# A change to a kernel

A Trainium2 kernel in Tile. Each change is traced through the code before it is run; then its result is given, and at the end why.

## The inputs

From the reference program:

~~~python
D_MODEL = 1024
BATCH = 1
SEQ = 512
DEPTH = 1
CHUNK = 64
CONV_WIDTH = 31
CONV_DIM = D_MODEL
RWKV_DIM = D_MODEL
RWKV_HEAD = 64
RWKV_HEADS = RWKV_DIM // RWKV_HEAD
DECAY_LORA = 64
AAA_LORA = 64
GATE_LORA = 128
D_FF = 4 * D_MODEL
N_BRANCH = 2
RMS_EPS = 1e-6
LN_EPS = 1e-5
GN_EPS = 64e-5
RWKV_COLS = 3 * RWKV_DIM + DECAY_LORA + AAA_LORA + GATE_LORA
IN_COLS = 2 * CONV_DIM + RWKV_COLS + N_BRANCH * D_MODEL
kernel_name = 'hybrid_conformer_rwkv7_adaln_block'
_first_inputs = setup_inputs
_narrow_inputs = setup_inputs
~~~

The reference program's inputs, by name, type and shape:

~~~text
x: float32 [1, 512, 1024]
c: float32 [1, 1024]
w_ada: float32 [1, 1024, 6144]
b_ada: float32 [1, 6144]
g_norm1: float32 [1, 1024]
w_in: float32 [1, 1024, 7424]
conv_w: float32 [1, 31, 1024]
conv_b: float32 [1, 1024]
conv_ln_g: float32 [1, 1024]
conv_ln_b: float32 [1, 1024]
w_conv_pw: float32 [1, 1024, 1024]
b_conv_pw: float32 [1, 1024]
rwkv_mix: float32 [1, 3328]
rwkv_w0: float32 [1, 1024]
rwkv_w2: float32 [1, 64, 1024]
rwkv_a0: float32 [1, 1024]
rwkv_a2: float32 [1, 64, 1024]
rwkv_g2: float32 [1, 128, 1024]
rwkv_k_k: float32 [1, 1024]
rwkv_k_a: float32 [1, 1024]
rwkv_r_k: float32 [1, 16, 64]
rwkv_gn_g: float32 [1, 1024]
rwkv_gn_b: float32 [1, 1024]
w_rwkv_o: float32 [1, 1024, 1024]
w_out: float32 [1, 1024, 1024]
g_norm2: float32 [1, 1024]
w_ff1: float32 [1, 1024, 4096]
w_ff2: float32 [1, 4096, 1024]
g_final: float32 [1024]
~~~

## The kernel

This version passes the check below.

~~~python
from contextlib import ExitStack
import concourse.bass as bass
import concourse.tile as tile
from concourse import mybir
from concourse._compat import with_exitstack
F32 = mybir.dt.float32
F32R = mybir.dt.float32r
AF = mybir.ActivationFunctionType
ALU = mybir.AluOpType
AX = mybir.AxisListType
PSUM = bass.MemoryType.PSUM
P = 128
T = 512
D = 1024
KC = 8
C = 64
NCH = 8
TAPS = 31
WINDOWS = ("ccg|gg", "ccg|gg", "ccg|ggg", "gggg|gg")
PAD = TAPS - 1
KAPPA = 0.6065306597126334
VEC = {}
_n = 0
for _name, _w in (
    ("c", 8), ("b_ada", 48), ("g_norm1", 8), ("conv_b", 8), ("ln_g", 8), ("ln_b", 8), ("b_pw", 8),
    ("mix", 26), ("w0", 8), ("a0", 8), ("k_k", 8), ("k_a", 8), ("r_k", 8), ("gn_g", 8), ("gn_b", 8),
    ("g_norm2", 8), ("g_final", 8), ("conv_w", 8 * TAPS),
):
    VEC[_name] = (_n, _w)
    _n += _w
NVEC = _n
CST = {}
_n = 0
for _name, _w in (("e4", 512), ("ident", 128), ("gmask", 128), ("blk", 128), ("blk32", 32)):
    CST[_name] = (_n, _w)
    _n += _w
NCST = _n
@with_exitstack
def tile_block(ctx: ExitStack, tc: tile.TileContext, xT, vec, cst, x0, w_ada, w_in, w2a2, g2w,
               w_pw, w_o, w_out, w_ff1, w_ff2, out, dbg=None):
    nc = tc.nc
    sb = ctx.enter_context(tc.tile_pool(name="sb", bufs=1))
    pools = {}
    ps = ctx.enter_context(tc.tile_pool(name="ps", bufs=1, space=PSUM))
    dve, act, pool, pe = nc.vector, nc.scalar, nc.gpsimd, nc.tensor
    cnt = [0]
    def nm(s):
        cnt[0] += 1
        return f"{s}{cnt[0]}"
    A2 = {"BK", "Pt", "s4", "X", "tm", "TT", "kk", "co", "w2t"}
    def t2k(shape=(P, T), dt=F32, tag="t2k", bufs=9):
        home = sb if tag == "t2k" else pools["A2" if tag in A2 else "A"]
        return home.tile(list(shape), dt, name=nm(tag), tag=tag, bufs=bufs)
    def b8(dt=F32, shape=(P, 4, T)):
        return sb.tile(list(shape), dt, name=nm("b8"), tag="b8", bufs=4)
    def g8(dt=F32, shape=(P, 4, T)):
        return pools["B"].tile(list(shape), dt, name=nm("g8"), tag="g8", bufs=8)
    def psum(tag, bufs, shape=(P, T)):
        return ps.tile(list(shape), F32, name=nm(tag), tag=tag, bufs=bufs)
    def pmisc(shape=(P, T)):
        return psum("misc", 3, shape)
    vt = sb.tile([P, NVEC], F32, name="vt")
    ct = sb.tile([P, NCST], F32, name="ct")
    def V(name, j=0, w=1):
        o = VEC[name][0] + j
        return vt[:, o:o + w]
    def K(name):
        o, w = CST[name]
        return ct[:, o:o + w]
    ident, gmask, blk, blk32 = (K(n) for n in ("ident", "gmask", "blk", "blk32"))
    ones = sb.tile([P, P], F32, name="ones")
    pool.memset(ones, 1.0)
    cmask = sb.tile([P, T], F32, name="cmask")
    pool.memset(cmask, 1.0)
    pool.memset(cmask.rearrange("p (c t) -> p c t", t=C)[:, :, 0:1], 0.0)
    e4 = K("e4").rearrange("p (q c) -> p q c", c=P)
    cols = sb.tile([P, 136], F32, name="cols")
    ada = cols[:, 0:48]
    mix1 = cols[:, 48:74]
    ka1 = cols[:, 74:82]
    G1 = cols[:, 82:90]
    G2 = cols[:, 90:98]
    eps = cols[:, 98:101]
    csil = cols[:, 104:112]
    for i, e in enumerate((1e-6, 1e-5, 64e-5)):
        pool.memset(eps[:, i:i + 1], e)
    def ada_sum(m, half, pieces, alloc, by_pe=()):
        c0 = m * D + half * 512
        acc = sb.tile([P, 512], F32, name=nm("asum"), tag="asum", bufs=2)
        kc, first, rest = 0, True, []
        for n in pieces:
            wa = alloc(n)
            nc.sync.dma_start(wa, w_ada[kc * P:(kc + n) * P, c0:c0 + 512].rearrange("(k p) c -> p k c", p=P))
            for i in range(n):
                if kc in by_pe:
                    rest.append((wa[:, i, :], csil[:, kc:kc + 1]))
                elif first:
                    dve.tensor_scalar(acc, wa[:, i, :], csil[:, kc:kc + 1], None, ALU.mult)
                    first = False
                else:
                    dve.scalar_tensor_tensor(acc, wa[:, i, :], csil[:, kc:kc + 1], acc, ALU.mult, ALU.add)
                kc += 1
        return rest + [(acc, ones[:, 0:1])]
    def ada_col(m, sums):
        pc = psum("misc", 3, (P, 8))
        for half in range(2):
            for j in range(4):
                o = pc[:, half * 4 + j:half * 4 + j + 1]
                for i, (w, col) in enumerate(sums[half]):
                    pe.matmul(o, w[:, j * P:(j + 1) * P], col, start=i == 0, stop=i == len(sums[half]) - 1)
        dve.tensor_tensor(ada[:, m * 8:m * 8 + 8], pc, V("b_ada", m * 8, 8), ALU.add)
    def ada_part(m, pieces, alloc):
        ada_col(m, [ada_sum(m, half, pieces, alloc) for half in range(2)])
    def rms_sum(src, ssum, kc, eng):
        if kc == 0:
            act.activation(ssum, src, AF.Square)
        else:
            sq = sb.tile([P, T], F32, name=nm("nsq"), tag="nsq", bufs=2)
            act.activation(sq, src, AF.Square)
            eng.tensor_tensor(ssum, ssum, sq, ALU.add)
    def bcast_rows(dst, rows):
        for q in range(4):
            pe.matmul(dst[:, q * P:(q + 1) * P], e4[:, q, :], rows, start=True, stop=True)
    def rms_finish(ssum, ei, ps_alloc=pmisc):
        pq = ps_alloc((P, P))
        ssum = ssum if isinstance(ssum, list) else [ssum]
        for q in range(4):
            for i, sm in enumerate(ssum):
                pe.matmul(pq[32 * q:32 * q + 32, :], ones[:, 0:32], sm[:, q * P:(q + 1) * P], start=i == 0,
                          stop=i == len(ssum) - 1, tile_position=(0, 32 * q))
        rt = sb.tile([P, P], F32, name=nm("nrm"), tag="nrm", bufs=1)
        act.activation(rt, pq, AF.Sqrt, scale=1.0 / D, bias=eps[:, ei:ei + 1])
        dve.reciprocal(rt, rt)
        pr = ps_alloc((P, T))
        bcast_rows(pr, rt)
        return pr
    def pair(al=None):
        t = [(al or b8)(F32R) for _ in range(2)]
        return lambda kc: t[kc // 4][:, kc % 4, :]
    last, last_low = [None], [None]
    def wload(src, r0, c0, keep=None, eng=None):
        raw = (keep or sb).tile([P, KC, P], F32, name=nm("raw"), tag="kraw" if keep else "raw", bufs=4 if keep else 2)
        nc.sync.dma_start(raw, src[r0:r0 + D, c0:c0 + P].rearrange("(k p) c -> p k c", p=P))
        wH = sb.tile([P, KC, P], F32R, name=nm("wH"), tag="wH", bufs=2)
        wL = sb.tile([P, KC, P], F32R, name=nm("wL"), tag="wL", bufs=2)
        act.copy(wH, raw)
        i = (eng or pool).tensor_tensor(wL, raw, wH, ALU.subtract)
        if not eng:
            last_low[0] = i
        return wH, wL, raw
    def wmul(w, aH, aL):
        wH, wL, raw = w
        acc = psum("mm", 2)
        for kc in range(KC):
            pe.matmul(acc, wH[:, kc, :], aH(kc), start=kc == 0, stop=False)
            pe.matmul(acc, wH[:, kc, :], aL(kc), start=False, stop=False)
            last[0] = pe.matmul(acc, wL[:, kc, :], aH(kc), start=False, stop=kc == KC - 1)
        return acc
    def dense(src, r0, c0, aH, aL):
        return wmul(wload(src, r0, c0), aH, aL)
    def after_dense():
        return tc.issue_after(last[0].ins)
    def shift_col(dst, raw, col):
        with tc.issue_after(last_low[0].ins):
            pool.tensor_tensor(raw, raw, col.unsqueeze(2).to_broadcast([P, KC, P]), ALU.mult)
        red = t2k((P, P))
        dve.reduce_sum(red, raw.rearrange("p k c -> p c k"), AX.X)
        with after_dense():
            pe.matmul(dst, red, ones[:, 0:1], start=True, stop=True)
    def w_in_block(c0):
        return dense(w_in, 0, c0, hH, hL)
    def shifted(acc, dst, j):
        act.activation(dst, acc, AF.Copy, scale=mix1[:, j:j + 1])
        dve.scalar_tensor_tensor(dst[:, 1:T], acc[:, 0:T - 1], V("mix", j), dst[:, 1:T], ALU.mult, ALU.add)
    st0 = ExitStack()
    start = st0.enter_context(tc.tile_pool(name="start", bufs=1))
    nc.sync.dma_start(vt, vec)
    xt = [start.tile([P, 4, T], F32, name=nm("xb"), tag="xb", bufs=2) for i in range(2)]
    for i in range(4):
        nc.sync.dma_start(xt[i // 2][:, i % 2 * 2:i % 2 * 2 + 2, :], xT[i * 256:(i + 1) * 256].rearrange("(k p) t -> p k t", p=P))
    act.activation(csil, V("c", 0, 8), AF.Silu)
    x0f = lambda kc: xt[kc // 4][:, kc % 4, :]
    wan = lambda n: start.tile([P, n, 512], F32, name=nm("wa"), tag="wa", bufs=4)
    ssum = t2k()
    for kc in range(KC):
        rms_sum(x0f(kc), ssum, kc, dve)
    a0 = ada_sum(1, 0, (4, 4), wan, (5,))
    nc.sync.dma_start(ct[:, 0:512], cst[:, 0:512])
    pr = rms_finish(ssum, 0)
    rs = t2k()
    act.copy(rs, pr)
    for kc in range(KC):
        pool.tensor_tensor(x0f(kc), x0f(kc), rs, ALU.mult)
    a1 = ada_sum(1, 1, (4, 2, 2), wan, ())
    ada_col(1, [a0, a1])
    dve.scalar_tensor_tensor(G1, ada[:, 8:16], 1.0, V("g_norm1", 0, 8), ALU.add, ALU.mult)
    early = [D, 0, D + P, P]
    ew = [wload(w_in, 0, c0, start, eng) for c0, eng in zip(early[:2], (dve, pool))]
    gal = lambda dt: start.tile([P, 4, T], dt, name=nm("g8"), tag="g8", bufs=4)
    gH, gL = pair(gal), pair(gal)
    for kc in range(KC):
        act.activation(gH(kc), x0f(kc), AF.Copy, scale=G1[:, kc:kc + 1])
        dve.scalar_tensor_tensor(gL(kc), x0f(kc), G1[:, kc:kc + 1], gH(kc), ALU.mult, ALU.subtract)
    dve.tensor_scalar(mix1, V("mix", 0, 26), -1.0, 1.0, ALU.mult, ALU.add)
    dve.tensor_scalar(ka1, V("k_a", 0, 8), -1.0, 1.0, ALU.mult, ALU.add)
    eacc, zs = [], {}
    def early_mul(i):
        if i % 2:
            zs[i // 2] = sb.tile([P, PAD + T], F32, name=nm("z"), tag="z", bufs=3)
            pool.memset(zs[i // 2][:, 0:PAD], 0.0)
            ea = zs[i // 2][:, PAD:]
        else:
            ea = start.tile([P, T], F32, name=nm("ea"), tag="ea", bufs=2)
        act.copy(ea, wmul(ew[i], gH, gL))
        eacc.append(ea)
    early_mul(0)
    early_mul(1)
    ew += [wload(w_in, 0, c0, start) for c0 in early[2:]]
    ada_part(0, (4, 4), wan)
    early_mul(2)
    early_mul(3)
    nc.sync.dma_start(ct[:, 512:], cst[:, 512:])
    hH, hL = pair(), pair()
    for kc in range(KC):
        t = t2k()
        dve.tensor_scalar(t, x0f(kc), G1[:, kc:kc + 1], ada[:, kc:kc + 1], ALU.mult, ALU.add)
        act.copy(hH(kc), t)
        dve.tensor_tensor(hL(kc), t, hH(kc), ALU.subtract)
    R0 = 2 * D
    xwa = t2k()
    sgx = sb.tile([P, T], F32, name="sgx")
    shifted(w_in_block(R0 + 3 * D), xwa, 24)
    act.activation(xwa[0:64, :], xwa[0:64, :], AF.Tanh)
    XW, XA = (sb.tile([P, T], F32R, name=n) for n in ("XW", "XA"))
    low = t2k()
    act.copy(XW[0:64], xwa[0:64])
    act.copy(XA[64:128], xwa[64:128])
    dve.tensor_tensor(low[0:64], xwa[0:64], XW[0:64], ALU.subtract)
    dve.tensor_tensor(low[64:128], xwa[64:128], XA[64:128], ALU.subtract)
    act.copy(XW[64:128], low[0:64])
    act.copy(XA[0:64], low[64:128])
    shifted(w_in_block(R0 + 3 * D + P), sgx, 25)
    act.activation(sgx, sgx, AF.Sigmoid)
    pcol = psum("misc", 3, (P, 4))
    for i in range(4):
        shift_col(pcol[:, i:i + 1], ew[i][2], ada[:, 0:8])
    ecol = cols[:, 112:116]
    act.copy(ecol, pcol)
    for p in range(2):
        act.activation(eacc[2 * p], eacc[2 * p], AF.Sigmoid, bias=ecol[:, 2 * p:2 * p + 1])
        za = eacc[2 * p + 1]
        dve.scalar_tensor_tensor(za, za, ecol[:, 2 * p + 1:2 * p + 2], eacc[2 * p], ALU.add, ALU.mult)
    st0.close()
    csum = sb.tile([P, T], F32, name="csum")
    dram = ctx.enter_context(tc.tile_pool(name="dram", bufs=1, space=bass.MemoryType.DRAM))
    conv_d = [dram.tile([P, T], F32, name=f"conv{j}", tag=f"conv{j}") for j in range(KC)]
    def conv_in(p):
        acc_b = w_in_block(D + p * P)
        sz = t2k(tag="cv", bufs=2)
        act.activation(sz, acc_b, AF.Sigmoid)
        z = sb.tile([P, PAD + T], F32, name=nm("z"), tag="z", bufs=3)
        pool.memset(z[:, 0:PAD], 0.0)
        acc_a = w_in_block(p * P)
        dve.tensor_tensor(z[:, PAD:], acc_a, sz, ALU.mult)
        return z
    def conv_taps(p, z):
        w = lambda j: V("conv_w", p * TAPS + j)
        o = csum if p == 0 else t2k(tag="co", bufs=1)
        act.activation(o, z[:, 0:T], AF.Identity, scale=w(0), bias=V("conv_b", p))
        for j in range(1, TAPS):
            dve.scalar_tensor_tensor(o, z[:, j:j + T], w(j), o, ALU.mult, ALU.add)
        nc.sync.dma_start(conv_d[p], o)
        if p:
            (dve if p == 7 else pool).tensor_tensor(csum, csum, o, ALU.add)
    NB = 2
    yo_d = [dram.tile([P, T], F32, name=f"yo{j}", tag=f"yo{j}") for j in range(KC)]
    vb_d = [dram.tile([P, T], F32, name=f"vb{j}", tag=f"vb{j}") for j in range(KC)]
    def r3(ap):
        return ap.rearrange("p (c t) -> p c t", t=C)
    def atile(tag, shape, bufs=1):
        return pools["A2" if tag in A2 else "A"].tile(list(shape), F32, name=nm(tag), tag=tag, bufs=bufs)
    class Grp:
        pass
    def group_k(g):
        G = Grp()
        blocks = [g * NB + b for b in range(NB)]
        G.k, G.a, G.sg, G.vb = [], [], [], []
        pss = pmisc((P, NB, P))
        for b, p in enumerate(blocks):
            k = t2k(tag="kk", bufs=2)
            shifted(w_in_block(R0 + D + p * P), k, 8 + p)
            G.k.append(k)
            w2t = pools["A2"].tile([P, 2, P], F32, name=nm("w2t"), tag="w2t", bufs=1)
            nc.sync.dma_start(w2t, w2a2[:, :, p * P:(p + 1) * P])
            w2H = pools["A2"].tile([P, 2, P], F32R, name=nm("w2H"), tag="w2H", bufs=1)
            w2L = pools["A2"].tile([P, P], F32R, name=nm("w2L"), tag="w2L", bufs=1)
            act.copy(w2H, w2t)
            for i in range(2):
                o = slice(64 * i, 64 * i + 64)
                pool.tensor_tensor(w2L[o], w2t[o, i], w2H[o, i], ALU.subtract)
            with after_dense():
                pw, pa = pmisc(), pmisc()
                for i, (dst, X) in enumerate(((pw, XW), (pa, XA))):
                    o = slice(64 * i, 64 * i + 64)
                    pe.matmul(dst, w2H[:, i], X, start=True, stop=False)
                    pe.matmul(dst, w2L[o], X[o], start=False, stop=True)
            sg = t2k()
            act.activation(sg, pw, AF.Sigmoid, bias=V("w0", p))
            a = t2k()
            act.activation(a, pa, AF.Sigmoid, bias=V("a0", p))
            G.sg.append(sg)
            G.a.append(a)
        for b, p in enumerate(blocks):
            sq = t2k()
            act.activation(sq, G.k[b], AF.Square, scale=V("k_k", p))
            with after_dense():
                for q in range(4):
                    pe.matmul(pss[32 * q:32 * q + 32, b, :], blk32, sq[:, q * P:(q + 1) * P], start=True, stop=True,
                              tile_position=(0, 32 * q))
        rn = t2k((P, NB, P), tag="rn", bufs=1)
        G.sqrt = act.activation(rn, pss, AF.Sqrt)
        dve.tensor_scalar(rn, rn, 1e-12, None, ALU.max)
        dve.reciprocal(rn, rn)
        G.rn = rn
        return G
    def group_prep(g, G):
        blocks = [g * NB + b for b in range(NB)]
        G.AR = atile("AR", (P, NB, NCH, 2 * C))
        G.UV = atile("UV", (P, NB, NCH, 2, C))
        G.bkT = atile("bkT", (P, NB, NCH, 2, C))
        G.G = atile("G", (P, NB, 2, NCH, P))
        G.PC = atile("PC", (P, NB, NCH), 2)
        Pts, Pis, BKs, kps = [], [], [], []
        for b, p in enumerate(blocks):
            cum = G.sg[b]
            dve.tensor_tensor_scan(cum, cmask, cum, 0.0, ALU.mult, ALU.add)
            Pt = atile("Pt", (P, NCH, C + 1), 2)
            pool.memset(Pt[:, :, 0:1], 1.0)
            with tc.issue_after(G.sqrt.ins):
                act.activation(Pt[:, :, 1:], r3(cum), AF.Exp, scale=-KAPPA)
            pool.tensor_copy(G.PC[:, b, :], Pt[:, :, C])
            Pi = t2k()
            with tc.issue_after(G.sqrt.ins):
                act.activation(Pi, cum, AF.Exp, scale=KAPPA)
            Pts.append(Pt)
            Pis.append(Pi)
        def decay_k(b, p):
            k, a = G.k[b], G.a[b]
            prn = pmisc()
            with after_dense():
                bcast_rows(prn, G.rn[:, b, :])
            kkn = t2k()
            dve.scalar_tensor_tensor(kkn, k, V("k_k", p), prn, ALU.mult, ALU.mult)
            dve.scalar_tensor_tensor(G.AR[:, b, :, 0:C], r3(kkn), -1.0, Pts[b][:, :, 0:C], ALU.mult, ALU.mult)
            BK = atile("BK", (P, NCH, 3 * C), 2)
            pool.tensor_tensor(kkn, kkn, a, ALU.mult)
            dve.tensor_tensor(BK[:, :, C:2 * C], r3(kkn), r3(Pis[b]), ALU.mult)
            act.activation(a, a, AF.Identity, scale=V("k_a", p), bias=ka1[:, p:p + 1])
            kp = t2k()
            pool.tensor_tensor(kp, k, a, ALU.mult)
            dve.tensor_tensor(BK[:, :, 0:C], r3(kp), r3(Pis[b]), ALU.mult)
            act.copy(BK[64:128, :, 2 * C:3 * C], BK[64:128, :, 0:C])
            BKs.append(BK)
            kps.append(kp)
        def load_r(b, p):
            r = t2k()
            shifted(w_in_block(R0 + p * P), r, p)
            return r
        def mul_r(b, p, r):
            dve.tensor_tensor(G.AR[:, b, :, C:2 * C], r3(r), Pts[b][:, :, 1:], ALU.mult)
            dve.scalar_tensor_tensor(r, r, V("r_k", p), kps[b], ALU.mult, ALU.mult)
        def load_v(b, p):
            v = t2k()
            shifted(w_in_block(R0 + 2 * D + p * P), v, 16 + p)
            return v
        def products(b, p, r, v):
            BK = BKs[b]
            for cq in range(2):
                pt = pmisc((P, 4, 2, C))
                for i in range(4):
                    pe.transpose(pt[:, i].rearrange("p e t -> p (e t)"), BK[:, cq * 4 + i, 0:2 * C], ident)
                cs = slice(cq * 4, cq * 4 + 4)
                act.copy(G.bkT[:, b, cs, 0, :], pt[:, :, 0, :])
                act.copy(G.bkT[0:64, b, cs, 1, :], pt[64:128, :, 1, :])
                act.copy(G.bkT[64:128, b, cs, 1, :], pt[0:64, :, 1, :])
            for e in range(2):
                for cq in range(2):
                    pg = pmisc((P, 4, P))
                    for i in range(4):
                        c = cq * 4 + i
                        pe.matmul(pg[:, i, :], BK[64 * e:64 * e + 64, c, C * e:C * e + 2 * C],
                                  G.AR[64 * e:64 * e + 64, b, c, :], start=True, stop=True)
                    dve.tensor_tensor(G.G[:, b, e, cq * 4:cq * 4 + 4, :], pg,
                                      gmask.unsqueeze(1).to_broadcast([P, 4, P]), ALU.mult)
            pb = pmisc()
            pe.matmul(pb, blk, r, start=True, stop=True)
            vb = t2k()
            dve.tensor_tensor(vb, pb, v, ALU.mult)
            nc.sync.dma_start(vb_d[g * NB + b], vb)
            pv = pmisc((P, 4, 2, C))
            for i in range(4):
                pe.transpose(pv[:, i].rearrange("p e t -> p (e t)"), v[:, i * P:(i + 1) * P], ident)
            for par in range(2):
                for e in range(2):
                    act.copy(G.UV[64 * e:64 * e + 64, b, par::2, e, :], pv[64 * par:64 * par + 64, :, e, :])
        rs, vs = [], []
        rs.append(load_r(0, blocks[0]))
        decay_k(0, blocks[0])
        mul_r(0, blocks[0], rs[0])
        vs.append(load_v(0, blocks[0]))
        decay_k(1, blocks[1])
        rs.append(load_r(1, blocks[1]))
        mul_r(1, blocks[1], rs[1])
        with after_dense():
            products(0, blocks[0], rs[0], vs[0])
        vs.append(load_v(1, blocks[1]))
        with after_dense():
            products(1, blocks[1], rs[1], vs[1])
    def group_solve(G):
        U = NB * NCH
        AD = atile("s4", (P, 2, NB, NCH, 32), 2)
        for q in range(4):
            d, e = q % 2, 1 - q // 2
            for h in range(2):
                act.copy(AD[32 * q:32 * q + 32, h], G.G[32 * q:32 * q + 32, :, e, :, 32 * d:32 * d + 32])
        AT = atile("s4", (P, 32, 32), 2)
        dve.transpose(AT, AD.rearrange("p h b c t -> p t (h b c)"))
        X = atile("X", (P, 32, 16))
        nc.sync.dma_start(X, x0.rearrange("p (t c) -> p t c", c=16))
        tmp = atile("tm", (P, 144))
        for s in range(31):
            n, w = 31 - s, s // 2 + 1
            tv = tmp[:, 0:n * w].rearrange("p (t c) -> p t c", c=w)
            dve.tensor_tensor(tv, AT[:, s + 1:32, s].unsqueeze(2).to_broadcast([P, n, w]),
                              X[:, s, 0:w].unsqueeze(1).to_broadcast([P, n, w]), ALU.mult)
            dve.tensor_tensor(X[:, s + 1:32, 0:w], X[:, s + 1:32, 0:w], tv, ALU.add)
        Xf = atile("s4", (P, 32, 16, 2), 2)
        act.copy(Xf[:, :, :, 0], X)
        dve.stream_shuffle(Xf[:, :, :, 1], X, [(i + 16) % 32 for i in range(32)])
        Xv = Xf.rearrange("p t c h -> p t (c h)")
        T1 = atile("s4", (P, 32, 32), 2)
        dve.transpose(T1.rearrange("p u c -> p c u"), Xv.rearrange("p t c -> p c t"))
        TT = atile("TT", (P, 32, 32))
        G.solved = dve.transpose(TT.rearrange("p u t -> p t u"), Xv)
        for q in range(4):
            d, e = q % 2, 1 - q // 2
            act.copy(G.G[32 * q:32 * q + 32, :, e, :, 32 * d:32 * d + 32],
                     TT[32 * q:32 * q + 32, 0:U, :].rearrange("p (b c) t -> p b c t", b=NB))
        G.T1, G.TT = T1, TT
    def group_solve2(G):
        U = NB * NCH
        T1, TT = G.T1, G.TT
        W = atile("s4", (P, U, 32), 2)
        pw = pmisc((P, U, 32))
        px = pmisc((P, NB, NCH, 32))
        for lo in (0, 64):
            e = 1 - lo // 64
            for u in range(U):
                pe.matmul(pw[lo + 32:lo + 64, u, :], G.G[lo:lo + 32, u // NCH, e, u % NCH, 32:64], T1[lo:lo + 32, u, :],
                          start=True, stop=True, tile_position=(lo, lo + 32))
            act.copy(W[lo + 32:lo + 64], pw[lo + 32:lo + 64])
            for u in range(U):
                pe.matmul(px[lo:lo + 32, u // NCH, u % NCH, :], W[lo + 32:lo + 64, u, :], TT[lo + 32:lo + 64, u, :],
                          start=True, stop=True, tile_position=(lo + 32, lo))
            act.copy(G.G[lo:lo + 32, :, e, :, 32:64], px[lo:lo + 32])
    def group_chain(G):
        Y = atile("Yt", (P, NCH // 2, NB, 2, C))
        S = None
        heads = [(b, e) for b in range(NB) for e in range(2)]
        for c in range(NCH):
            pf = psum("ch", 2, (P, NB, C))
            for b, e in heads:
                lo, ot = 64 * e, 64 * (1 - e)
                if S is not None:
                    pe.matmul(pf[ot:ot + 64, b, :], G.AR[lo:lo + 64, b, c, 0:C], S[lo:lo + 64, b, :],
                              start=True, stop=False)
                pe.matmul(pf[ot:ot + 64, b, :], G.G[lo:lo + 64, b, e, c, 0:C], G.UV[lo:lo + 64, b, c, e, :],
                          start=S is None, stop=True)
            Fs = atile("F", (P, NB, C), 2)
            act.copy(Fs, pf)
            pu = psum("ch", 2, (P, NB, C))
            for b, e in heads:
                ot = 64 * (1 - e)
                pe.matmul(pu[ot:ot + 64, b, :], G.G[ot:ot + 64, b, e, c, 0:C], Fs[ot:ot + 64, b, :],
                          start=True, stop=True)
            act.copy(G.UV[64:128, :, c, 0, :], pu[64:128])
            dve.tensor_copy(G.UV[0:64, :, c, 1, :], pu[0:64])
            if c < NCH - 1:
                pn = psum("ch", 2, (P, NB, C))
                for b, e in heads:
                    lo = 64 * e
                    pe.matmul(pn[lo:lo + 64, b, :], G.bkT[:, b, c, e, :], G.UV[:, b, c, e, :], start=True, stop=True)
                Sn = atile("S", (P, NB, C), 2)
                pcb = G.PC[:, :, c].unsqueeze(2).to_broadcast([P, NB, C])
                if S is None:
                    dve.tensor_tensor(Sn, pn, pcb, ALU.mult)
                else:
                    sp = atile("sp", (P, NB, C))
                    dve.tensor_tensor(sp, pn, S, ALU.add)
                    dve.tensor_tensor(Sn, sp, pcb, ALU.mult)
            if c % 2 == 1:
                py = psum("Y", 1, (P, NB, 2, C))
                for b in range(NB):
                    for cc in (c - 1, c):
                        o = py[64 * (cc % 2):64 * (cc % 2) + 64, b]
                        if cc:
                            pe.matmul(o, G.AR[:, b, cc, C:2 * C], Sd[cc % 3][:, b], start=True, stop=False)
                        for e in range(2):
                            pe.matmul(o[:, e, :], G.G[:, b, e, cc, C:2 * C], G.UV[:, b, cc, e, :], start=not cc, stop=not cc or e == 1)
                act.copy(Y[:, c // 2], py)
            if c < NCH - 1:
                S = Sn
                for e in range(2):
                    act.copy(Sd[(c + 1) % 3][64 * e:64 * e + 64, :, e, :], S[64 * e:64 * e + 64])
        return Y
    def group_post(g, G, Y, keep=False):
        N = NCH * NB
        Yv = Y.rearrange("p c b e i -> p (c b e) i")
        st = atile("st", (P, 4, N))
        dve.reduce_sum(st[:, 0, :], Yv, AX.X)
        dve.tensor_scalar(st[:, 0, :], st[:, 0, :], 1.0 / C, None, ALU.mult)
        dve.tensor_tensor(Yv, Yv, st[:, 0, :].unsqueeze(2).to_broadcast([P, N, C]), ALU.subtract)
        sq = atile("sq", (P, N, C))
        act.activation(sq, Yv, AF.Square)
        dve.reduce_sum(st[:, 1, :], sq, AX.X)
        act.activation(st[:, 2, :], st[:, 1, :], AF.Sqrt, scale=1.0 / C, bias=eps[:, 2:3])
        dve.reciprocal(st[:, 3, :], st[:, 2, :])
        dve.tensor_tensor(Yv, Yv, st[:, 3, :].unsqueeze(2).to_broadcast([P, N, C]), ALU.mult)
        for b in range(NB):
            p = g * NB + b
            o = t2k(tag="vb", bufs=2)
            nc.sync.dma_start(o, vb_d[p])
            G.vb.append(o)
            pt = pmisc()
            for c in range(NCH // 2):
                pe.transpose(pt[:, c * P:(c + 1) * P], Y[:, c, b].rearrange("p e i -> p (e i)"), ident)
            dve.scalar_tensor_tensor(o, pt, V("gn_g", p), o, ALU.mult, ALU.add)
            g2t = pools["A"].tile([P, P], F32, name=nm("g2t"), tag="g2t", bufs=1)
            nc.sync.dma_start(g2t, g2w[:, p * P:(p + 1) * P])
            pg = pmisc()
            pe.matmul(pg, g2t, sgx, start=True, stop=True)
            dve.scalar_tensor_tensor(o, o, V("gn_b", p), pg, ALU.add, ALU.mult)
            if g < 3:
                nc.sync.dma_start(yo_d[p], o)
    stA, stA2 = ExitStack(), ExitStack()
    pools["A"] = stA.enter_context(tc.tile_pool(name="rwkv", bufs=1))
    pools["A2"] = stA2.enter_context(tc.tile_pool(name="rwkv2", bufs=1))
    GT0 = R0 + 3 * D + 2 * P
    gate_d = [dram.tile([P, T], F32, name=f"gate{j}", tag=f"gate{j}") for j in range(16)]
    def gate_in(j):
        t = t2k(tag="cv", bufs=2)
        act.activation(t, w_in_block(GT0 + j * P), AF.Sigmoid)
        nc.sync.dma_start(gate_d[j], t)
    def gate_out(j):
        t = t2k()
        nc.sync.dma_start(t, gate_d[j])
        return t
    def window(items):
        for kind in items:
            if kind == "g":
                gate_in(next(blocks_g))
                continue
            j = next(blocks_c)
            zs[j] = conv_in(j)
            if j < 4:
                conv_taps(j - 2, zs[j - 2])
            with tc.issue_after(G.solved.ins):
                conv_taps(j, zs[j])
    blocks_c, blocks_g = iter(range(2, 8)), iter(range(16))
    Sd = [pools["A"].tile([P, NB, 2, C], F32, name=f"Sd{i}") for i in range(3)]
    for t in Sd:
        pool.memset(t, 0.0)
    G = group_k(0)
    group_prep(0, G)
    for g in range(4):
        group_solve(G)
        win = WINDOWS[g].split("|")
        window(win[0])
        with after_dense():
            group_solve2(G)
        if g == 3:
            pm = psum("misc", 3)
            pe.matmul(pm, ones, csum, start=True, stop=True)
            mean = t2k()
            act.activation(mean, pm, AF.Copy, scale=1.0 / D)
            vsum = csum
            ct8 = []
            for j in range(KC):
                ct8.append(t2k())
                nc.sync.dma_start(ct8[j], conv_d[j])
            for j in range(KC):
                t = ct8[j]
                dve.tensor_tensor(t, t, mean, ALU.subtract)
                rms_sum(t, vsum, j, dve)
            plr = rms_finish(vsum, 1, lambda shape: psum("misc", 3, shape))
            stA2.close()
        Y = group_chain(G)
        if g == 3:
            break
        window(win[1])
        Gn = group_k(g + 1)
        group_prep(g + 1, Gn)
        group_post(g, G, Y)
        G = Gn
    group_post(3, G, Y)
    stC = ExitStack()
    cpool = stC.enter_context(tc.tile_pool(name="convh", bufs=1))
    cal = lambda dt: cpool.tile([P, 4, T], dt, name=nm("c8"), tag="c8", bufs=4)
    cH, cL = pair(cal), pair(cal)
    for j in range(KC):
        t = ct8[j]
        dve.tensor_tensor(t, t, plr, ALU.mult)
        act.activation(t, t, AF.Silu, scale=V("ln_g", j), bias=V("ln_b", j))
        act.copy(cH(j), t)
        dve.tensor_tensor(cL(j), t, cH(j), ALU.subtract)
    adac = lambda n: cpool.tile([P, n, 512], F32, name=nm("adac"), tag="adac", bufs=2)
    window(win[1])
    for j in range(KC):
        gt = gate_out(j)
        acc = dense(w_pw, 0, j * P, cH, cL)
        dve.scalar_tensor_tensor(gt, acc, V("b_pw", j), gt, ALU.add, ALU.mult)
        nc.sync.dma_start(gate_d[j], gt)
        if j in (0, 2):
            if j == 0:
                sums = []
            sums.append(ada_sum(2, j // 2, (1,) * 8, adac))
        if j == 4:
            with after_dense():
                ada_col(2, sums)
            sums = [ada_sum(4, 0, (1,) * 8, adac)]
    yH, yL = pair(), pair()
    for j in range(KC):
        if j < 6:
            t = t2k()
            nc.sync.dma_start(t, yo_d[j])
        else:
            t = G.vb[j - 6]
        act.copy(yH(j), t)
        dve.tensor_tensor(yL(j), t, yH(j), ALU.subtract)
    stC.close()
    stA.close()
    pools["B"] = ctx.enter_context(tc.tile_pool(name="late", bufs=1))
    adan = lambda n: pools["B"].tile([P, n, 512], F32, name=nm("adaw"), tag="adaw", bufs=2)
    mH, mL = pair(g8), pair(g8)
    x1t = [pools["B"].tile([P, 4, T], F32, name=nm("x1"), tag="x1", bufs=2) for i in range(2)]
    x1 = lambda j: x1t[j // 4][:, j % 4, :]
    for j in range(KC):
        gt, m1 = gate_out(8 + j), gate_out(j)
        acc = dense(w_o, 0, j * P, yH, yL)
        dve.tensor_tensor(gt, acc, gt, ALU.mult)
        dve.tensor_tensor(gt, gt, m1, ALU.add)
        act.copy(mH(j), gt)
        dve.tensor_tensor(mL(j), gt, mH(j), ALU.subtract)
        if j == 1:
            sums.append(ada_sum(4, 1, (4, 4), adan))
        if j == 3:
            with after_dense():
                ada_col(4, sums)
            dve.scalar_tensor_tensor(G2, ada[:, 32:40], 1.0, V("g_norm2", 0, 8), ALU.add, ALU.mult)
        if j == 4:
            sums = [ada_sum(3, 0, (4, 4), adan)]
        if j in (3, 6):
            i = j // 6
            nc.sync.dma_start(x1t[i], xT[i * 512:(i + 1) * 512].rearrange("(k p) t -> p k t", p=P))
    ssum = t2k()
    gH, gL = pair(g8), pair(g8)
    EARLY = 3
    for j in range(KC):
        acc = dense(w_out, 0, j * P, mH, mL)
        dve.scalar_tensor_tensor(x1(j), acc, ada[:, 16 + j:17 + j], x1(j), ALU.mult, ALU.add)
        act.activation(gH(j), x1(j), AF.Copy, scale=G2[:, j:j + 1])
        dve.scalar_tensor_tensor(gL(j), x1(j), G2[:, j:j + 1], gH(j), ALU.mult, ALU.subtract)
        rms_sum(x1(j), ssum, j, dve)
        if j == 1:
            sums.append(ada_sum(3, 1, (4, 4), adan))
        if j == 3:
            with after_dense():
                ada_col(3, sums)
            pcol = psum("misc", 3, (P, 4))
            for f in range(EARLY):
                raw = pools["B"].tile([P, KC, P], F32, name=nm("kraw"), tag="kraw", bufs=1)
                nc.sync.dma_start(raw, w_ff1[:, f * P:(f + 1) * P].rearrange("(k p) c -> p k c", p=P))
                shift_col(pcol[:, f:f + 1], raw, ada[:, 24:32])
            fcol = cols[:, 116:116 + EARLY]
            act.copy(fcol, pcol[:, 0:EARLY])
    rH, rL = pair(g8), pair(g8)
    def relu2(f, src, bias=None):
        t = t2k()
        if bias is None:
            act.activation(t, src, AF.Relu)
        else:
            act.activation(t, src, AF.Relu, bias=bias)
        dve.tensor_tensor(t, t, t, ALU.mult)
        act.copy(rH(f), t)
        dve.tensor_tensor(rL(f), t, rH(f), ALU.subtract)
    pr = rms_finish(ssum, 0)
    h2H, h2L = pair(), pair()
    for kc in range(KC):
        t = t2k()
        dve.scalar_tensor_tensor(t, x1(kc), G2[:, kc:kc + 1], pr, ALU.mult, ALU.mult)
        act.activation(h2H(kc), t, AF.Identity, bias=ada[:, 24 + kc:25 + kc])
        dve.scalar_tensor_tensor(h2L(kc), t, ada[:, 24 + kc:25 + kc], h2H(kc), ALU.add, ALU.subtract)
    eacc = []
    for f in range(EARLY):
        ea = t2k()
        act.copy(ea, dense(w_ff1, 0, f * P, gH, gL))
        eacc.append(ea)
    for f in range(EARLY):
        dve.tensor_tensor(eacc[f], eacc[f], pr, ALU.mult)
        relu2(f, eacc[f], fcol[:, f:f + 1])
    for g in range(4):
        if g:
            rH, rL = pair(g8), pair(g8)
        for f in range(0 if g else EARLY, 8):
            relu2(f, dense(w_ff1, 0, (g * 8 + f) * P, h2H, h2L))
            if g == 0 and f in (3, 4):
                sums = sums + [ada_sum(5, f - 3, (4, 4), adan)] if f == 4 else [ada_sum(5, 0, (4, 4), adan)]
            if g == 0 and f == 6:
                with after_dense():
                    ada_col(5, sums)
        if g == 0:
            ssum = t2k()
        for j in range(KC):
            acc = dense(w_ff2, g * D, j * P, rH, rL)
            dve.scalar_tensor_tensor(x1(j), acc, ada[:, 40 + j:41 + j], x1(j), ALU.mult, ALU.add)
            if g == 3:
                rms_sum(x1(j), ssum, j, dve)
    pr = rms_finish(ssum, 0)
    for j in range(KC):
        y = t2k()
        dve.scalar_tensor_tensor(y, x1(j), V("g_final", j), pr, ALU.mult, ALU.mult)
        nc.sync.dma_start(out[j * P:(j + 1) * P, :], y)
_INS = ["xT", "vec", "cst", "x0", "w_ada", "w_in", "w2a2", "g2w", "w_pw", "w_o", "w_out", "w_ff1", "w_ff2"]
def _consts():
    import numpy as np
    c = np.zeros((P, NCST), np.float32)
    def put(name, a):
        o, w = CST[name]
        c[:, o:o + w] = a
    i = np.arange(P)
    put("ident", np.eye(P, dtype=np.float32))
    s, t = (i % 64)[:, None], (i % 64)[None, :]
    put("gmask", np.where((i < 64)[None, :], t > s, t >= s))
    put("blk", (i // 64)[:, None] == (i // 64)[None, :])
    put("blk32", (i // 64)[:, None] == (np.arange(32) // 16)[None, :])
    q = np.arange(4)
    put("e4", (i[:, None, None] == 32 * q[None, :, None] + 16 * (i // 64)[None, None, :]).reshape(P, 512))
    tt, cc = np.arange(32)[None, :, None], np.arange(16)[None, None, :]
    return c, (tt == 2 * cc + (i % 32 // 16)[:, None, None]).reshape(P, 512).astype(np.float32)
def _layout(inputs):
    import numpy as np
    def col(a):
        return np.asarray(a).reshape(-1, P).T
    I = {k: np.asarray(v) for k, v in inputs.items()}
    parts = {
        "c": col(I["c"]), "b_ada": col(I["b_ada"]), "g_norm1": col(I["g_norm1"]), "conv_b": col(I["conv_b"]),
        "ln_g": col(I["conv_ln_g"]), "ln_b": col(I["conv_ln_b"]), "b_pw": col(I["b_conv_pw"]),
        "mix": col(I["rwkv_mix"]), "w0": col(I["rwkv_w0"]), "a0": col(I["rwkv_a0"]), "k_k": col(I["rwkv_k_k"]),
        "k_a": col(I["rwkv_k_a"]), "r_k": col(I["rwkv_r_k"]), "gn_g": col(I["rwkv_gn_g"]), "gn_b": col(I["rwkv_gn_b"]),
        "g_norm2": col(I["g_norm2"]), "g_final": col(I["g_final"]),
        "conv_w": I["conv_w"].reshape(TAPS, 8, P).transpose(2, 1, 0).reshape(P, 8 * TAPS),
    }
    return {
        "xT": I["x"][0].T, "vec": np.concatenate([parts[n] for n in VEC], axis=1), "cst": _consts()[0], "x0": _consts()[1],
        "w_ada": I["w_ada"][0], "w_in": I["w_in"][0],
        "w2a2": np.concatenate([np.stack([I["rwkv_w2"][0], I["rwkv_a2"][0]], axis=1)] * 2, axis=0), "g2w": I["rwkv_g2"][0],
        "w_pw": I["w_conv_pw"][0], "w_o": I["w_rwkv_o"][0], "w_out": I["w_out"][0],
        "w_ff1": I["w_ff1"][0], "w_ff2": I["w_ff2"][0],
    }
def kernel(**inputs):
    import numpy as np
    import concourse.bacc as bacc
    from concourse.bass_utils import run_bass_kernel_spmd
    nc = bacc.Bacc("TRN2", target_bir_lowering=False, num_devices=1)
    laid = _layout(inputs)
    arrays, args = {}, []
    for name in _INS:
        a = np.ascontiguousarray(laid[name])
        arrays[f"in_{name}_dram"] = a
        args.append(nc.dram_tensor(f"in_{name}_dram", a.shape, mybir.dt.from_np(a.dtype), kind="ExternalInput").ap())
    args.append(nc.dram_tensor("out_0_dram", (D, T), F32, kind="ExternalOutput").ap())
    with tile.TileContext(nc) as tc:
        tile_block(tc, *args)
    r = run_bass_kernel_spmd(nc, [arrays], core_ids=[0])
    return np.ascontiguousarray(r.results[0]["out_0_dram"].T)[None]
~~~

## The check

Each version is built for the chip and then run in the instruction-level simulator with its race detector on. The run must end, and the outputs must be finite and agree with the reference within bounds. A version can fail by a data race, a semaphore race, a deadlock, NaN or inf, wrong values, a read of memory that it has not written, or a refusal by the build. The simulator fills memory that was never written with NaN and refuses most reads of bytes that still belong to an earlier tile. Tile gives a tile its slot at its first write; tiles of one tag take their slots in the order in which the code first writes them, while other ready work may be reordered; a deadlock over slots is found when the kernel is built.

## Change 1, to the kernel above

~~~diff
--- before.py
+++ after.py
@@ -48,7 +48,7 @@
         cnt[0] += 1
         return f"{s}{cnt[0]}"
     A2 = {"BK", "Pt", "s4", "X", "tm", "TT", "kk", "co", "w2t"}
-    def t2k(shape=(P, T), dt=F32, tag="t2k", bufs=9):
+    def t2k(shape=(P, T), dt=F32, tag="t2k", bufs=8):
         home = sb if tag == "t2k" else pools["A2" if tag in A2 else "A"]
         return home.tile(list(shape), dt, name=nm(tag), tag=tag, bufs=bufs)
     def b8(dt=F32, shape=(P, 4, T)):
@@ -58,7 +58,7 @@
     def psum(tag, bufs, shape=(P, T)):
         return ps.tile(list(shape), F32, name=nm(tag), tag=tag, bufs=bufs)
     def pmisc(shape=(P, T)):
-        return psum("misc", 3, shape)
+        return psum("misc", 2, shape)
     vt = sb.tile([P, NVEC], F32, name="vt")
     ct = sb.tile([P, NCST], F32, name="ct")
     def V(name, j=0, w=1):
@@ -102,7 +102,7 @@
                 kc += 1
         return rest + [(acc, ones[:, 0:1])]
     def ada_col(m, sums):
-        pc = psum("misc", 3, (P, 8))
+        pc = pmisc((P, 8))
         for half in range(2):
             for j in range(4):
                 o = pc[:, half * 4 + j:half * 4 + j + 1]
@@ -150,7 +150,7 @@
         return wH, wL, raw
     def wmul(w, aH, aL):
         wH, wL, raw = w
-        acc = psum("mm", 2)
+        acc = psum("mm", 3)
         for kc in range(KC):
             pe.matmul(acc, wH[:, kc, :], aH(kc), start=kc == 0, stop=False)
             pe.matmul(acc, wH[:, kc, :], aL(kc), start=False, stop=False)
@@ -241,7 +241,7 @@
     act.copy(XA[0:64], low[64:128])
     shifted(w_in_block(R0 + 3 * D + P), sgx, 25)
     act.activation(sgx, sgx, AF.Sigmoid)
-    pcol = psum("misc", 3, (P, 4))
+    pcol = pmisc((P, 4))
     for i in range(4):
         shift_col(pcol[:, i:i + 1], ew[i][2], ada[:, 0:8])
     ecol = cols[:, 112:116]
@@ -574,12 +574,8 @@
     group_prep(0, G)
     for g in range(4):
         group_solve(G)
-        win = WINDOWS[g].split("|")
-        window(win[0])
-        with after_dense():
-            group_solve2(G)
         if g == 3:
-            pm = psum("misc", 3)
+            pm = pmisc()
             pe.matmul(pm, ones, csum, start=True, stop=True)
             mean = t2k()
             act.activation(mean, pm, AF.Copy, scale=1.0 / D)
@@ -592,7 +588,13 @@
                 t = ct8[j]
                 dve.tensor_tensor(t, t, mean, ALU.subtract)
                 rms_sum(t, vsum, j, dve)
-            plr = rms_finish(vsum, 1, lambda shape: psum("misc", 3, shape))
+            plr = sb.tile([P, T], F32, name=nm("nsq"), tag="nsq", bufs=2)
+            act.copy(plr, rms_finish(vsum, 1))
+        win = WINDOWS[g].split("|")
+        window(win[0])
+        with after_dense():
+            group_solve2(G)
+        if g == 3:
             stA2.close()
         Y = group_chain(G)
         if g == 3:
@@ -676,7 +678,7 @@
         if j == 3:
             with after_dense():
                 ada_col(3, sums)
-            pcol = psum("misc", 3, (P, 4))
+            pcol = pmisc((P, 4))
             for f in range(EARLY):
                 raw = pools["B"].tile([P, KC, P], F32, name=nm("kraw"), tag="kraw", bufs=1)
                 nc.sync.dma_start(raw, w_ff1[:, f * P:(f + 1) * P].rearrange("(k p) c -> p k c", p=P))
~~~

### Trace

1. The diff, hunk by hunk.
 - `t2k(... bufs=9)` becomes `bufs=8`: tag "t2k" in `sb`, one [P, 512] fp32 slot (2 KiB per partition) fewer.
 - `pmisc` goes from `psum("misc", 3, ...)` to 2 banks.
 - `ada_col`: `pc` is now taken through `pmisc`, same tag.
 - `wmul`: tag "mm" goes from 2 to 3 banks.
 - Early `pcol`: through `pmisc`.
 - Main loop at g == 3: the `pm`/`mean`/`ct8`/`rms_sum` work moves ahead of `window(win[0])` and `group_solve2(G)`.
 - `plr` becomes an SBUF tile of tag "nsq" (bufs 2), filled by `act.copy` from `rms_finish(vsum, 1)`; `stA2.close()` stays after `group_solve2`.
 - Late `pcol`: through `pmisc`.

2. PSUM banks. misc 2 + mm 3 + ch 2 + Y 1 = 8 banks, and a partition has 8. The Trainium skill's PSUM page gives 8 banks of 2 KiB. Before it was 3 + 2 + 2 + 1 = 8. The total fits. All "misc" callers now agree on 2, and "mm" has a single caller.

3. Do two "misc" banks suffice everywhere? In `group_k`, `pss = pmisc((P, NB, P))` is named first, yet its first write is in the second block loop, `pe.matmul(pss[32 * q...` . In the first loop only `pw` and `pa` are alive: 2 banks. Each is freed by its own sigmoid, so block 1 can take them again, and `pss` after that. `bcast_rows(prn, ...)` in `group_prep` uses one bank, released by the `kkn` operation.

4. `group_solve2` has `pw` and `px`, first written in the order pw, px: 2 banks, both freed by `act.copy`. `products` takes `pt`, `pg`, `pb`, `pv` one after the other, each with its own evacuation. `group_post` takes `pt` then `pg`; `pt` is consumed by the first operation on `o`. `rms_finish` takes `pq` then `pr`; `pq` is read by the Sqrt before `pr` is written. Two are enough.

5. Long holders of "misc". The late `pr` after `rms_finish(ssum, 0)` is read in the `h2H` loop and again at `dve.tensor_tensor(eacc[f], eacc[f], pr, ALU.mult)`. Between these only `dense` runs, on tag "mm". `ada_col(5, sums)` comes later and needs one bank. The late `pcol` holds one bank across three `shift_col` calls, which write into it, and is freed by `act.copy(fcol, ...)` before `pq` is written. In the old code `plr` sat in PSUM through the whole of chain and post; with 2 banks that would have been tight, and the SBUF copy removes it.

6. Does the moved block read finished data? `csum` must hold all eight conv blocks. WINDOWS 0, 1 and 2 each hold two "c": p = 2..7, plus `conv_taps(j - 2, ...)` for j = 2, 3, giving p = 0 and 1. WINDOWS[3] is "gggg|gg", with no "c". So all of `csum` and `conv_d[0..7]` are written in code order before g = 3, whichever side of `window(win[0])` the block sits on. Closed by the string `"gggg|gg"`.

7. The new `plr` tile. Tag "nsq", [P, T] fp32, same shape as in `rms_sum`. In the loop j = 1..7 takes `sq` tiles, each freed by the add. `plr` then takes one of the two slots until the cH/cL loop; the next `rms_sum` is in the w_out loop, after that. `act.copy` reads PSUM and writes SBUF, legal for ScalarE. `dve.tensor_tensor(t, t, plr, ALU.mult)` now has two SBUF inputs, both full 128-partition tiles starting at partition 0. No fault.

8. The "t2k" slots, common phases. `group_k` leaves sg0, a0, sg1, a1 = 4, plus the `sq` tiles, up to 6. In `group_prep` Pi0 and Pi1 join: 6, then sg0 and sg1 die: 4. Then r0, kkn0, kp0: 7 at most, after which a0, Pi0, kkn0 go. With r0 and v0 held, and a1, Pi1, kkn1, kp1 added, the count is 6, and r1 comes as kkn1, a1 and Pi1 die. Eight slots are enough here.

9. The "t2k" slots in the g = 3 block. In write order:
 - `mean = t2k()`, first written by `act.activation(mean, pm, ...)`: slot 1.
 - `ct8.append(t2k())` with `nc.sync.dma_start(ct8[j], conv_d[j])` for j = 0..7: eight more tiles.
 Trip j = 0 takes slot 2, j = 3 takes slot 5, j = 6 takes slot 8. Trip j = 7 needs a ninth live slot, and `bufs=8` gives none. The old value 9 was exactly 1 + 8.

10. Can a slot come free for `ct8[7]`? `ct8[0]` to `ct8[6]` are read after `group_post(3, G, Y)` by `t = ct8[j]` ... `dve.tensor_tensor(t, t, plr, ALU.mult)`. That needs `plr`, which needs `rms_finish(vsum, 1)`, which needs `rms_sum(t, vsum, 7, dve)` on `ct8[7]`. None of the seven can be released first.

11. Can `mean` be released first? Its last reader is `dve.tensor_tensor(t, t, mean, ALU.subtract)` at j = 7, and this reads `ct8[7]`, whose DMA waits for the slot. The cycle is: DMA into `ct8[7]` waits for a slot; mean's slot waits for the j = 7 subtract; that subtract waits for the DMA.

12. Could reordering avoid it? `mean` could be delayed only behind the ct8 tiles if slots were taken out of order, but tiles of one tag are first written in code order, so `mean` comes first. Even the other order would need 9 live tiles at the j = 7 subtract, since both operands and the other seven must coexist. Moving the block changes nothing in this: no other t2k tile need be alive, and nine are still needed.

13. Remaining place: `window(win[0])` now follows the block, using `cv` and "mm" only; `stA2.close()` still follows `group_solve2`, the last user of the A2 tags. No further fault.

14. Weighing. The PSUM split, the moved reads and `plr` hold. The slot shortage is independent of schedule and input: nine t2k tiles must be alive at once with eight slots. It should be met while the kernel is being built, as a deadlock over slots, before any value is computed.

Verdict before the run: it deadlocks (chance of passing: 3 in 100).

### Result

The version deadlocked.

~~~text
DeadlockException: Deadlock detected!
Tile t2k753_4745 (needed by I-4746, InstDMACopy from kernel.py::586) is waiting for a slot of tag 't2k' of pool 'sb' (bufs=8); all of that tag's slots are held by t2k745_4729, t2k746_4731, t2k747_4733, t2k748_4735, t2k749_4737, t2k750_4739, t2k751_4741, t2k752_4743.
Tile g2t845_5301 (needed by I-5302, InstDMACopy from kernel.py::539) is waiting for a slot of tag 'g2t' of pool 'rwkv' (bufs=1); all of that tag's slots are held by g2t841_5288.
Tile wH882_5512 (needed by I-5514, InstTensorCopy from kernel.py::146) is waiting for a slot of tag 'wH' of pool 'sb' (bufs=2); all of that tag's slots are held by wH863_5417, wH877_5477.
Tile raw900_5605 (needed by I-5606, InstDMACopy from kernel.py::143) is waiting for a slot of tag 'raw' of pool 'sb' (bufs=2); all of that tag's slots are held by raw881_5510, raw895_5570.
If the tiles on a line above must be live at the same time, raise bufs= for their tag or give some of them another tag.
  line 784, in kernel: with tile.TileContext(nc) as tc:
~~~

## Trying a fix

Steps 9 to 11 found this: t2k753_4745 is `ct8[7]`; holders t2k745_4729 to t2k752_4743 are `mean` and `ct8[0]` to `ct8[6]`, under `bufs=8`. A repair needs a ninth home; giving `mean` a "nsq" slot keeps the reduced t2k count.

~~~diff
--- before.py
+++ after.py
@@ -578,5 +578,5 @@
             pm = pmisc()
             pe.matmul(pm, ones, csum, start=True, stop=True)
-            mean = t2k()
+            mean = sb.tile([P, T], F32, name=nm("nsq"), tag="nsq", bufs=2)
             act.activation(mean, pm, AF.Copy, scale=1.0 / D)
             vsum = csum
~~~

The eight `ct8` tiles then fill exactly eight t2k slots, and `group_post` uses only tag "vb". In "nsq", `mean` holds one slot and the `sq` tiles written while it lives take turns in the other; `plr` follows once one is free, so no cycle arises. No space is added. The remaining risk is a later fault that the build deadlock hid, chiefly from two misc banks or the longer-lived `ct8`; the counts speak against it. Chance of passing: 90 in 100.

The patched version passed the check.

The pass confirms that `mean` in "nsq" closes the slot cycle with `bufs=8` kept; the patched version was not run on a chip. It cures the fault. It gives up one "nsq" slot while `mean` lives, so the `sq` tiles cannot alternate between two. "`group_post` uses only tag "vb"" is true of its `t2k` calls alone: it also takes "st", "sq" and "g2t", and "misc" in PSUM. `bufs=9` in `t2k` is another place to mend.

## Why change 1 failed

The deciding rule comes from the message: a tile needs a free slot of its tag, and tiles of one tag that must live together need that many `bufs`. The need comes from the code: one `mean` and a list of eight, read again after `group_post`. Before the change `bufs=9` protected these lines, exactly enough for 1 + 8. The waits on `g2t`, `wH` and `raw` are likely consequences; the message does not name that link.

On a chip. The build stops while the instructions are being ordered, so no program exists and nothing reaches a chip.

The trace in hindsight. The forecast was right. Steps 9 to 11 decided it and hold.

Step 13 is false in "using `cv` and "mm" only": `window(win[0])` calls `gate_in`, whose `w_in_block` goes through `wload` and so also takes `raw`, `wH` and `wL`, two slots each. This did not affect the finding.

The result settles the slot doubt of steps 9 to 12. The failing version stopped in the build at this deadlock, so it did not show whether two "misc" banks suffice for the rest of the kernel, and nothing of the SBUF `plr` was run. The patched version keeps both, with eight `t2k` slots, and passes.

To carry over. When a change lowers `bufs` of a shared tag, count the tiles that must coexist at the widest point, here one operand tile plus a list loaded in full and read again later, and check whether any can be released before the last one is written.
